# A change to a kernel

A Trainium2 kernel in raw Bass. Each change is traced through the code before it is run; then its result is given, and at the end why.

## The inputs

From the reference program:

~~~python
D_MODEL = 1024
BATCH = 1
SEQ = 256
DEPTH = 1
DEC_BATCH = 8
DEC_SEQ = 8
PAST_LEN = 2048
PAGE_SIZE = 128
MIX_WIDTH = D_MODEL
RET_WIDTH = MIX_WIDTH // 2
RET_HEADS = 4
RET_HEAD_DIM = RET_WIDTH // RET_HEADS
MLSTM_WIDTH = MIX_WIDTH - RET_WIDTH
MLSTM_HEADS = 4
MLSTM_HEAD_DIM = MLSTM_WIDTH // MLSTM_HEADS
CONV_WIDTH = 4
CHUNK = 128
ROPE_BASE = 10000.0
N_EXPERTS = 32
TOP_K = 4
D_FF = D_MODEL
SWIGLU_LIMIT = 7.0
SWIGLU_ALPHA = 1.702
EXPERT_BLOCK = 128
N_MOD = 6
EPS = 1e-6
PROJ_SIZES = (RET_WIDTH, RET_WIDTH, RET_WIDTH, RET_WIDTH, 2 * MLSTM_WIDTH, MLSTM_WIDTH, MLSTM_WIDTH, MLSTM_HEADS, MLSTM_HEADS)
PROJ_COLS = sum(PROJ_SIZES)
kernel_name = 'hybrid_retention_mlstm_moe_step'
_drawn_inputs = setup_inputs
def setup_inputs(seed: int = 0) -> dict:
    key = jax.random.key(seed)
    ks = iter(jax.random.split(key, 32))
    f32 = jnp.float32
    def nrm(shape, scale):
        return jax.random.normal(next(ks), shape, f32) * scale
    return {
        'x_prompt': nrm((BATCH, SEQ, D_MODEL), 1.0),
        'x_sample': nrm((DEC_BATCH, DEC_SEQ, D_MODEL), 1.0),
        'c_prompt': nrm((BATCH, D_MODEL), 1.0),
        'c_sample': nrm((DEC_BATCH, D_MODEL), 1.0),
        'state_ret': nrm((DEPTH, DEC_BATCH, RET_HEADS, RET_HEAD_DIM, RET_HEAD_DIM), 0.5),
        'state_mlstm_c': nrm((DEPTH, DEC_BATCH, MLSTM_HEADS, MLSTM_HEAD_DIM, MLSTM_HEAD_DIM), 0.5),
        'state_mlstm_n': nrm((DEPTH, DEC_BATCH, MLSTM_HEADS, MLSTM_HEAD_DIM), 0.5),
        'state_mlstm_m': nrm((DEPTH, DEC_BATCH, MLSTM_HEADS), 1.0),
        'state_conv': nrm((DEPTH, DEC_BATCH, CONV_WIDTH - 1, 2 * MLSTM_WIDTH), 1.0),
        'w_mod': nrm((DEPTH, D_MODEL, N_MOD * D_MODEL), 0.5 * D_MODEL ** -0.5),
        'b_mod': nrm((DEPTH, N_MOD * D_MODEL), 0.02),
        'g_mix': 1.0 + nrm((DEPTH, D_MODEL), 0.02),
        'g_ffn': 1.0 + nrm((DEPTH, D_MODEL), 0.02),
        'w_in': nrm((DEPTH, D_MODEL, PROJ_COLS), D_MODEL ** -0.5),
        'b_igate': nrm((DEPTH, MLSTM_HEADS), 0.1),
        'b_fgate': jnp.linspace(3.0, 6.0, MLSTM_HEADS, dtype=f32)[None, :] + nrm((DEPTH, MLSTM_HEADS), 0.1),
        'w_conv': nrm((DEPTH, CONV_WIDTH, 2 * MLSTM_WIDTH), CONV_WIDTH ** -0.5),
        'b_conv': nrm((DEPTH, 2 * MLSTM_WIDTH), 0.02),
        'g_ret': 1.0 + nrm((DEPTH, RET_HEADS, RET_HEAD_DIM), 0.02),
        'g_mlstm': 1.0 + nrm((DEPTH, MLSTM_HEADS, MLSTM_HEAD_DIM), 0.02),
        'w_out': nrm((DEPTH, MIX_WIDTH, D_MODEL), MIX_WIDTH ** -0.5),
        'w_router': nrm((DEPTH, D_MODEL, N_EXPERTS), D_MODEL ** -0.5),
        'b_router': nrm((DEPTH, N_EXPERTS), 0.01),
        'w_up': nrm((DEPTH, N_EXPERTS, D_MODEL, 2 * D_FF), D_MODEL ** -0.5),
        'b_up': nrm((DEPTH, N_EXPERTS, 2 * D_FF), 0.02),
        'w_down': nrm((DEPTH, N_EXPERTS, D_FF, D_MODEL), D_FF ** -0.5),
        'b_down': nrm((DEPTH, N_EXPERTS, D_MODEL), 0.02),
        'g_final': 1.0 + nrm((D_MODEL,), 0.02),
    }
def setup_inputs(seed=0):
    import zlib
    import numpy as np
    out = dict(_drawn_inputs(seed))
    spreads = {}
    factors = {'g_ffn': 3.414,
     'g_ret': 7.69,
     'g_mlstm': 8.0,
     'b_router': 5.831,
     'b_up': 8.0,
     'b_down': 33.583,
     'g_final': 9.349}
    for name, (base, spread) in spreads.items():
        noise = np.random.default_rng([zlib.crc32(name.encode()), seed]).standard_normal(out[name].shape)
        drawn = base * np.exp(spread * noise) if base else spread * noise
        out[name] = __import__('jax').numpy.asarray(drawn.astype(out[name].dtype))
    for name, factor in factors.items():
        out[name] = (out[name] * factor).astype(out[name].dtype)
    return out
~~~

## The kernel

This version passes the check below. Parts that the changes do not touch are left out, as marked.

~~~python
import numpy as np
import concourse.bass as bass
from concourse import mybir
from contextlib import ExitStack
D = 1024
KD = D // 128
SEQ, NSEQ, TS = 256, 8, 8
NTOK = SEQ + NSEQ * TS
NT = 3
ROWS = [128, 128, 64]
H = 4
HD = 128
NE = 32
# ... lines 14 to 16 left out
PAST = 2048
# ... lines 18 to 20 left out
SLOT = 4096
def log_gamma():
    return np.log1p(-np.exp2(-5.0 - np.arange(H, dtype=np.float32))).astype(np.float32)
def constant_tables():
# ... lines 25 to 43 left out
    pos = np.stack([i, i + 128, PAST + i % TS], 1).astype(f)
# ... lines 45 to 63 left out
def build(nc, a):
    F32, BF, I32, U32 = mybir.dt.float32, mybir.dt.bfloat16, mybir.dt.int32, mybir.dt.uint32
    ALU, ACT, AX = mybir.AluOpType, mybir.ActivationFunctionType, mybir.AxisListType
    X = AX.X
# ... lines 68 to 70 left out
    with ctx:
        WORDS = 53100
        mem = ctx.enter_context(nc.sbuf_tensor("mem", [128, WORDS], F32))
        psum = ctx.enter_context(nc.psum_tensor("psum", [128, 8, 512], F32))
        def at(off, *shape):
            n = int(np.prod(shape))
            assert off + n <= WORDS, (off, shape)
            v = mem[:, off:off + n]
            if len(shape) == 1:
                return v
            names = "abcd"[:len(shape)]
            return v.rearrange(f"p ({' '.join(names)}) -> p {' '.join(names)}",
                               **{k: s for k, s in zip(names, shape)})
# ... lines 84 to 123 left out
        pos = at(take(NT * 33), NT, 33)
        gate = at(take(NT * 33), NT, 33)
        route = at(take(NT * NE), NT, NE)
# ... lines 127 to 136 left out
        nmax = at(take(4), 4)
        logit = at(take(96), NT, 32)
        pexp = at(take(96), NT, 32)
# ... lines 140 to 144 left out
        hT = at(o, KD, NTOK)
# ... lines 146 to 153 left out
        bparts = at_bf(o, 3 * D)
# ... lines 155 to 158 left out
        acc = yfin; o += 3072
        o3 = o
        mo = at(o, NT, 512); rg = at(o + 1536, NT, 512); xin = at(o, NT, D); gateA = xin
        h2p = at_bf(o, 3, NT, D); o += 3072
# ... lines 163 to 167 left out
        o5 = o
        qkT = at(o, KD, NTOK); o += KD * NTOK
        rT = at(o, KD, NTOK); xnT = rT; o += KD * NTOK
        x2 = at(o5 + 296, NT, D)
        sel = at(o5 + 3368, 4, NTOK)
        xnT2 = at(o5 + 4648, KD, NTOK); lgT = at(o5 + 4648, NTOK)
        gt_ = at(o5 + 3368, 2, 512); sg = at(o5 + 4392, 2, 512); li = at(o5 + 5416, 2, 512)
        actT = at(o5 + 6440, KD, 128); yd = at(o5 + 7464, 2, 512)
        gfin = li
        assert o5 + 7464 + 1024 <= WORDS, o5 + 8488
        vaug = at(o, NT, H, HD + 1); o += NT * H * (HD + 1)
        Wm = at(o, NT, H, 128); o += 1536
# ... lines 180 to 186 stand in the diff
        sT = at(o, H, 128); cbuf = at(o, KD, 27); o += 512
        tmpB = at(o, H, 128); o += 512
        km = at(o, NT, 512); o += 1536
        gtok = at(o, NT, 8); o += 24
# ... lines 191 to 198 stand in the diff
            return tmpA.rearrange("p h j -> p (h j)")[0:n, 0:H * n]
        sems = {}
        def S(name):
            if name not in sems:
                sems[name] = ctx.enter_context(nc.semaphore(name))
            return sems[name]
        loaded = [S(f"slot{c}_loaded") for c in range(6)]
        used = [S(f"slot{c}_used") for c in range(6)]
# ... lines 207 to 217 left out
        def flat(bank0, n):
            return psum[:, bank0:bank0 + -(-n // 512), :].rearrange("p b n -> p (b n)")[:, 0:n]
        def chained(eng, name):
            n = [0]
            def step(ins):
                n[0] += 1
                ins.then_inc(S(name), 1)
                eng.wait_ge(S(name), n[0])
# ... lines 226 to 229 left out
        NCH = len(CH)
        USES = [len(range(c, NCH, 4)) if c < 4 else 0 for c in range(6)]
# ... lines 232 to 258 left out
        GROUPS = [(0, 0), (1, 0), (0, 1), (1, 1), (0, 2), (1, 2)]
        def tok(t):
            return slice(128 * t, 128 * t + ROWS[t])
        block = ctx.enter_context(nc.Block())
        @block.sync
        def _(sp):
            sp.dma_start(crow[0:1, :], a["c_prompt"]).then_inc(S("c_in"), 16)
            sp.dma_start(crow[1:9, :], a["c_sample"]).then_inc(S("c_in"), 16)
            sp.dma_start(at(C0, CW), a["tables"]).then_inc(S("tables_in"), 16)
            for n in range(2):
                sp.dma_start(slot8(n), chunk_source(CH[n])).then_inc(loaded[n], 16)
            sp.dma_start(xin[:, 0:2, :], a["x_prompt"][0].rearrange("(t p) d -> p t d", p=128)).then_inc(S("x_in"), 16)
            sp.dma_start(xin[0:64, 2, :], a["x_sample"].rearrange("b t d -> (b t) d")).then_inc(S("x_in"), 16)
            for n in range(2, NCH):
                if n >= 4:
                    sp.wait_ge(used[n % 4], n // 4)
                sp.dma_start(slot8(n % 4), chunk_source(CH[n])).then_inc(loaded[n % 4], 16)
            def expert_chunk(e, c):
                if c < 4:
                    src = a["w_up"][0][e, 256 * c:256 * (c + 1), :].rearrange("(j p) n -> p j n", p=128)
                    dst = at(c * SLOT, 2, 2 * D)
                else:
# ... lines 281 to 294 stand in the diff
                    sp.wait_ge(used[c], e + USES[c])
                    expert_chunk(e, c)
            sp.wait_ge(S("counts_ready"), 1)
            most = sp.value_load(counts_i[0:1, NE:NE + 1], min_val=0, max_val=NTOK)
            with sp.If(most > BIG_BLOCK):
                with sp.Fori(1, ROUNDS) as r:
                    with sp.Fori(0, NE) as e:
                        for c in range(6):
                            sp.wait_ge(used[c], r * NE + e + USES[c])
                            expert_chunk(e, c)
            with sp.Else():
                sp.nop()
            sp.wait_ge(S("y_out"), 16 * 2)
            sp.wait_ge(S("state_out"), 16 * STORES)
        @block.tensor
        def _(pe):
# ... lines 311 to 328 left out
            def mod_rows(name, n):
# ... lines 330 to 336 left out
                last.then_inc(used[n % 4], 1)
                pe.wait_ge(used[n % 4], n // 4 + 1)
# ... lines 339 to 359 left out
            for n in range(4, 20):
# ... lines 361 to 365 left out
                if name.startswith("mqk"):
                    for m in range(4):
# ... lines 368 to 372 left out
                        if m == 3:
                            last.then_inc(used[n % 4], 1)
                            pe.wait_ge(used[n % 4], n // 4 + 1)
# ... lines 376 to 378 left out
                else:
                    for t in range(NT):
# ... lines 381 to 391 left out
                        if t == 2:
                            last.then_inc(used[n % 4], 1)
                            pe.wait_ge(used[n % 4], n // 4 + 1)
# ... lines 395 to 427 left out
                if name == "rv":
                    for h in range(2 * H):
                        src = (rq, rk)[h // H]
# ... lines 431 to 457 left out
            def scores(g):
                kind, t = GROUPS[g]
                n = ROWS[t]
                src = qkT if kind else rT
# ... lines 462 to 468 left out
            for g, (kind, t) in enumerate(GROUPS):
                n = ROWS[t]
                w = HD + kind
                src = qkT if kind else rT
# ... lines 473 to 484 left out
                if t < 2:
                    if t == 1:
                        pe.wait_ge(S("carried"), kind + 1)
                        for h in range(H):
                            last = pe.matmul(psum[0:n, 3 + h // 2, 129 * (h % 2):129 * (h % 2) + w],
                                             src[:, h, tok(t)], Cst[:, kind, h, 0:w], start=True, stop=True)
# ... lines 491 to 496 left out
                                         kt[0:n, t, 128 * h:128 * h + 128], v, start=True, stop=True)
                    last.then_inc(S("state_done"), 1)
# ... lines 499 to 511 stand in the diff
                        if i == 0:
                            pe.wait_ge(S("carried"), 4)
# ... lines 514 to 519 left out
                        if kind:
                            last = pe.matmul(psum[:, 0, NSEQ * h:NSEQ * h + NSEQ], km[0:64, 2, 128 * h:128 * h + 128],
# ... lines 522 to 525 left out
            pe.transpose(psum[0:4, 0, 128:256], Cst[:, 1, :, HD], ident).then_inc(S("n_rows"), 1)
            pe.wait_ge(S("y_ready"), 6)
            for k in range(KD):
# ... lines 529 to 536 left out
                last.then_inc(S("proj2"), 1)
            def gate_rows(i0, n0):
                i = i0
                for t in range(NT):
                    for n in range(2):
                        pe.wait_ge(S("evac2"), i - 5)
                        for u in range(4):
                            last = pe.matmul(psum[0:ROWS[t], i % 6, 128 * u:128 * u + 128], sel[:, u, tok(t)],
                                             modr[:, n0 + n, :], start=True, stop=True)
                        last.then_inc(S("proj2"), 1)
# ... lines 547 to 550 left out
            for t in range(NT):
                for u in range(2):
                    i = 2 * t + u
                    w = take_chunk(20 + u)
# ... lines 555 to 562 stand in the diff
            pe.nop().then_inc(used[1], 1)
            gate_rows(KD + 6, 10)
            pe.wait_ge(S("xn2_ready"), 3)
            i = KD + 12
            for k in range(KD):
                pe.wait_ge(S("evac2"), i - 5)
                for t in range(NT):
                    last = pe.transpose(psum[:, i % 6, tok(t)], yfin[0:ROWS[t], t, 128 * k:128 * k + 128],
                                        ident[0:ROWS[t], 0:ROWS[t]])
                last.then_inc(S("proj2"), 1)
                i += 1
            pe.wait_ge(S("h2_ready"), 1)
            for k in range(KD):
                last = pe.matmul(psum[0:32, 6, 0:NTOK], wr[:, k, :], hT[:, k, :], start=(k == 0), stop=(k == KD - 1))
            last.then_inc(S("routerT"), 1)
# ... lines 578 to 584 stand in the diff
                last.then_inc(S("h2_rows"), 1)
            pe.wait_ge(S("lgT_ready"), 1)
            for t in range(NT):
                last = pe.transpose(psum[0:ROWS[t], 7, 32 * t:32 * t + 32], lgT[0:32, tok(t)], ident[0:32, 0:32])
            last.then_inc(S("logits"), 1)
            pe.wait_ge(S("route_ready"), 1)
            for t in range(NT):
                n = ROWS[t]
                for s in range(t):
                    pe.matmul(psum[0:n, 6, 32 * t:32 * t + 32], ones[:, 0:n], route[:, s, :], start=(s == 0), stop=False)
# ... lines 595 to 611 left out
            def up_products(slots, weights):
# ... lines 613 to 615 left out
                if slots == 64:
                    return [(psum[64 * q:64 * q + 64, lin, :], weights[:, D * lin + 512 * q:D * lin + 512 * q + 512])
                            for lin in range(2) for q in range(2)]
                return [(psum[:, b, :], weights[:, 512 * b:512 * b + 512]) for b in range(4)]
            def up(it, slots):
                for c in range(4):
                    pe.wait_ge(loaded[c], 16 * (it + USES[c] + 1))
                    w = at(c * SLOT, 2, 2 * D)
                    for j in range(2):
                        for out, moving in up_products(slots, w[:, j, :]):
# ... lines 626 to 631 stand in the diff
            def turn_activations(it, slots):
                pe.wait_ge(S("act_ready"), it + 1)
                for j in range(KD * slots // 128):
                    last = pe.transpose(flat(0, D)[:, 128 * j:128 * j + 128],
                                        gt_.rearrange("p u n -> p (u n)")[:, 128 * j:128 * j + 128], ident)
                last.then_inc(S("act_turned"), 1)
            def down(it, slots):
# ... lines 639 to 644 left out
                for c in (4, 5):
                    pe.wait_ge(loaded[c], 16 * (it + USES[c] + 1))
# ... lines 647 to 656 left out
                last[0].then_inc(used[4], 1)
                last[1].then_inc(used[5], 1)
            def scatter(it, t):
                if t < 2:
                    for u in range(2):
                        last = pe.matmul(psum[:, 6 - 2 * t + u, :], G[:, tok(t)], yd[:, u, :], start=True, stop=True)
                else:
                    for u in range(2):
                        last = pe.matmul(psum[64 * u:64 * u + 64, 6, :], G[:, tok(t)], yd[:, u, :],
                                         start=True, stop=True)
                last.then_inc(S("scattered"), 1)
# ... lines 668 to 674 stand in the diff
                pe.wait_ge(S("G_ready"), it + 1)
                pe.wait_ge(S("added"), 3 * it + 1)
# ... lines 677 to 681 left out
                pe.wait_ge(S("added"), 3 * it + 2)
                for t in range(NT):
                    n = ROWS[t]
                    last = pe.transpose(psum[:, 7, tok(t)], Pg[0:n, t, :], ident[0:n, 0:n])
                last.then_inc(S("Pg_turned"), 1)
                scatter(it, 2)
                pe.wait_ge(S("added"), 3 * it + 3)
                by_size(pe, count, lambda slots: down(it, slots))
            def last_scatter(its):
                pe.wait_ge(S("G_ready"), its + 1)
                pe.wait_ge(S("y_copied"), its + 1)
                pe.wait_ge(S("added"), 3 * its + 1)
                for t in range(NT):
                    if t == 2:
                        pe.wait_ge(S("added"), 3 * its + 2)
                    scatter(its, t)
            gather(0, None)
            with pe.Fori(0, NE) as e:
                count = pe.value_load(counts_i[0:1, bass.ds(e, 1)], min_val=0, max_val=NTOK)
                count_next = pe.value_load(counts_i[0:1, bass.ds(e + 1, 1)], min_val=0, max_val=NTOK)
                expert(0, e, e, count, count_next)
            most = pe.value_load(counts_i[0:1, NE:NE + 1], min_val=0, max_val=NTOK)
            with pe.If(most > BIG_BLOCK):
                with pe.Fori(1, ROUNDS) as r:
                    gather(r * (NE + 1), None)
                    with pe.Fori(0, NE) as e:
                        expert(r, e, r * NE + e, None, None)
                last_scatter(NE * ROUNDS)
# ... lines 710 to 712 left out
        def _(act):
            for dst, src in ((prow[0:4, :], a["w_conv"][0]), (prow[4:5, :], a["b_conv"]),
                             (prow[5:6, :], a["g_mix"]), (prow[6:7, :], a["g_ffn"]),
                             (prow[7:31, :], a["state_conv"][0].rearrange("b j n -> (b j) n"))):
                act.dma_start(dst, src).then_inc(S("params_in"), 16)
            act.dma_start(nrow[0:32, :], a["state_mlstm_n"][0].rearrange("b h d -> (b h) d")).then_inc(S("nstate_in"), 16)
            for t in range(4):
                src = a["b_mod"][0].rearrange("(n t j) -> t n j", t=4, j=128)[t]
                act.dma_start(bmod[32 * t:32 * t + 32, :, :], src.partition_broadcast(32)).then_inc(S("bmod_in"), 16)
# ... lines 722 to 733 left out
            def evac(name, pairs):
# ... lines 735 to 737 left out
                act.copy(*pairs[-1]).then_inc(S("evacuated"), 1)
# ... lines 739 to 753 left out
            def evac_modT(n):
                src = psum[:, bq(f"modT{n}"), 0:128].rearrange("p (t c) -> p t c", t=4)[:, :, 0:9]
# ... lines 756 to 763 left out
            for n in range(4, 20):
# ... lines 765 to 773 left out
                else:
                    for t in range(NT):
                        b = bq(f"{name}_{t}")
                        if name == "mv":
                            def dst(n_, c0, c1):
                                return vaug[0:n_, t, c0 // 128:c1 // 128, 0:128]
                        else:
                            def dst(n_, c0, c1):
                                return DST[name][0:n_, t, c0:c1]
                        if t < 2:
                            src = psum[:, b, :]
                            if name == "mv":
                                src = src.rearrange("p (h e) -> p h e", h=4)
                            evac(f"{name}_{t}", [(dst(128, 0, 512), src)])
                        else:
                            pairs = []
                            for u in range(2):
                                src = psum[64 * u:64 * u + 64, b, 0:256]
                                if name == "mv":
                                    src = src.rearrange("p (h e) -> p h e", h=2)
# ... lines 794 to 843 left out
            act.dma_start(a["m_p"][0], gt["mt"][127:128, 1, :]).then_inc(S("state_out"), 16)
            act.dma_start(a["m_s"][0], gt["mt"][TS - 1:64:TS, 2, :]).then_inc(S("state_out"), 16)
            act.wait_ge(S("carried"), 3)
            act.dma_start(a["ret_p"][0, 0].rearrange("h d e -> d h e"), Cst[:, 0, :, 0:HD]).then_inc(S("state_out"), 16)
            act.wait_ge(S("carried"), 4)
            act.dma_start(a["c_p"][0, 0].rearrange("h d e -> d h e"), Cst[:, 1, :, 0:HD]).then_inc(S("state_out"), 16)
# ... lines 850 to 857 stand in the diff
            act.wait_ge(S("n_copied"), 1)
            act.dma_start(a["n_s"][0].rearrange("b h d -> (b h) d"), tmpB[0:32, 0, :]).then_inc(S("state_out"), 16)
            act.dma_start(a["n_p"][0, 0], tmpB[0:4, 1, :]).then_inc(S("state_out"), 16)
# ... lines 861 to 865 left out
            def evac2(i, dst, n, cols=512):
                act.wait_ge(S("proj2"), i + 1)
                act.copy(dst, psum[0:n, i % 6, 0:cols]).then_inc(S("evac2"), 1)
# ... lines 869 to 884 left out
            for k in range(KD):
                evac2(i, xnT2[:, k, :], 128, NTOK)
# ... lines 887 to 901 stand in the diff
                last = act.activation(pexp[0:n, t, :], logit[0:n, t, :], ACT.Exp, bias=nmax[0:n, t:t + 1])
            last.then_inc(S("softmax_exp"), 1)
            def copy_gathered(i, count):
                def copy(slots):
                    act.wait_ge(S("gathered"), i + 1)
                    act.copy(xg[:, :, 0:slots], flat(4, D).rearrange("p (k s) -> p k s", k=KD)[:, :, 0:slots])\
                       .then_inc(S("xg_ready"), 1)
                by_size(act, count, copy)
            def expert(r, e, it, count, count_next):
                ig = r * (NE + 1) + e
# ... lines 912 to 916 left out
                def turned(slots):
                    n = 8 * slots
                    act.wait_ge(S("act_turned"), it + 1)
                    act.copy(actT.rearrange("p j s -> p (j s)")[:, 0:n], flat(0, n)).then_inc(S("actT_ready"), 1)
# ... lines 921 to 925 left out
                act.copy(G, psum[:, 7, 0:NTOK]).then_inc(S("G_ready"), 1)
                act.wait_ge(used[4], it + 1)
                act.wait_ge(used[5], it + 1)
                act.copy(yd.rearrange("p u n -> p (u n)"), flat(2, D)).then_inc(S("y_copied"), 1)
# ... lines 930 to 957 left out
            act.wait_ge(S("state_out"), 16 * STORES)
            act.wait_ge(S("conv_out"), 32)
        @block.gpsimd
        def _(pool):
# ... lines 962 to 971 left out
            pool.memset(vaug[:, :, :, HD:HD + 1], 1.0).then_inc(S("zeroed"), 1)
# ... lines 973 to 977 left out
            rstd(rs[:, 0:3], ss[:, 0:3], 1.0 / D).then_inc(S("rstd_ready"), 1)
            def mod_bias(n):
                pool.wait_ge(S("evacuated"), Q[f"mod{n}"] + 1)
                pool.tensor_tensor(modr[:, n, :], modr[:, n, :], bmod[:, n, :], ALU.add).then_inc(S("mod_biased"), 1)
# ... lines 982 to 993 left out
            for k in range(KD):
                last = pool.tensor_copy(cbuf[:, k, 3:27].rearrange("p (b j) -> p b j", b=NSEQ), xps[:, k, :, TS:TS + 3])
# ... lines 996 to 998 left out
            pool.wait_ge(S("projected"), Q["rg_2"] + 1)
            pool.dma_start(gnorm[:, 0, :], a["g_ret"][0].rearrange("h d -> (h d)").partition_broadcast(128)).then_inc(S("gnorm_in"), 16)
# ... lines 1001 to 1008 stand in the diff
            def mask_values(i):
                h = i % H
                v = vaug[0:64, 2, h, 0:HD] if i >= H else rv[0:64, 2, 128 * h:128 * h + 128]
                pool.tensor_tensor(vmask[0:64, :, :], v.unsqueeze(1).to_broadcast([64, NSEQ, HD]),
                                   K("seqmask")[0:64, :].unsqueeze(2).to_broadcast([64, NSEQ, HD]),
                                   ALU.mult).then_inc(S("vmask_ready"), 1)
            pool.wait_ge(S("mod_biased"), 12)
            load_state(0)
            load_state(1)
            pool.wait_ge(S("gnorm_in"), 32)
            pool.wait_ge(S("gate_act"), 2)
            for t in range(NT):
                n = ROWS[t]
# ... lines 1022 to 1027 stand in the diff
            pool.wait_ge(S("conv_out"), 32)
            mask_values(0)
            def head_rstd(g):
                pool.wait_ge(S("moments"), g + 1)
                n = ROWS[GROUPS[g][1]]
# ... lines 1033 to 1035 left out
            for i in range(1, 2 * H):
                pool.wait_ge(S("stateS_done"), i)
# ... lines 1038 to 1074 stand in the diff
            def pick_bias(e):
                col = bass.ds(e, 1) if not isinstance(e, int) else slice(e, e + 1)
                pool.tensor_copy(bsel, K("biasrow")[:, col].to_broadcast([128, 128])).then_inc(S("bsel_ready"), 1)
            pick_bias(0)
            with pool.Fori(0, NE) as e:
                expert(0, e, e)
            pool.wait_ge(S("counts_ready"), 1)
            most = pool.value_load(counts_i[0:1, NE:NE + 1], min_val=0, max_val=NTOK)
# ... lines 1083 to 1088 left out
            for t in range(NT):
                pool.wait_ge(S("squares"), 7 + t)
                n = ROWS[t]
                rstd(rs[0:n, t:t + 1], ss[0:n, t:t + 1], 1.0 / D).then_inc(S("rstd3"), 1)
        @block.vector
        def _(dve):
            step = chained(dve, "dve_step")
            TT, TSC, STT = dve.tensor_tensor, dve.tensor_scalar, dve.scalar_tensor_tensor
# ... lines 1097 to 1100 left out
            def modulate(src, coef, shift, n0, g_row, sem):
# ... lines 1102 to 1110 left out
                TT(seqs(hT), seqs(hT), cols(modT[:, n0:n0 + 8, 1:9]), ALU.add).then_inc(S(sem), 1)
# ... lines 1112 to 1154 left out
            TSC(gt["fabs"], gt["fabs"], 1.0, None, ALU.add).then_inc(S("fabs_ready"), 1)
            dve.wait_ge(S("fexp"), 2)
            STT(gt["fpre"], gt["fpre"], 0.0, gt["fabs"], ALU.min, ALU.subtract).then_inc(S("logf_ready"), 1)
# ... lines 1158 to 1202 left out
            TT(cdec[:, 1, :].rearrange("p (b h) -> p b h", h=H), m0all, mlS.rearrange("p h b -> p b h"),
               ALU.subtract).then_inc(S("exps_in"), 1)
# ... lines 1205 to 1216 left out
            for g, (kind, t) in enumerate(GROUPS):
# ... lines 1218 to 1241 left out
                def carry_samples():
                    for h in range(H):
# ... lines 1244 to 1250 stand in the diff
                        else:
                            for b in range(NSEQ):
                                STT(s0[:, b, :], s0[:, b, :], cdec[:, 1, H * b + h:H * b + h + 1], ps[:, b, :],
# ... lines 1254 to 1257 left out
                            last = TT(nh(1), nh(1), psum[:, 0, NSEQ * h:NSEQ * h + NSEQ], ALU.add)
# ... lines 1259 to 1295 left out
                TT(z, nrm[0:n], z, ALU.mult).then_inc(S("y_ready"), 1)
            dve.wait_ge(S("x2_in"), 32)
            dve.wait_ge(S("evac2"), KD + 6)
            for t in range(NT):
                n = ROWS[t]
                for u in range(2):
                    i = 2 * t + u
# ... lines 1303 to 1309 stand in the diff
                TSC(yfin[0:ROWS[t], t, :], x2[0:ROWS[t], t, :], rs[0:ROWS[t], t:t + 1], None, ALU.mult)\
# ... lines 1311 to 1334 stand in the diff
            last.then_inc(S("softmax_in"), 1)
            dve.wait_ge(S("softmax_in"), 1)
# ... lines 1337 to 1339 left out
            for k in range(4):
                for t in range(NT):
                    n = ROWS[t]
                    if k == 0:
                        last = TSC(route[0:n, t, :], K("eidx")[0:n, :], idxf[0:n, t, 0:1], None, ALU.is_equal)
                    else:
                        last = STT(route[0:n, t, :], K("eidx")[0:n, :], idxf[0:n, t, k:k + 1], route[0:n, t, :],
                                   ALU.is_equal, ALU.add)
# ... lines 1348 to 1363 stand in the diff
            step(last)
            step(TSC(pos, pos, -1.0, None, ALU.add))
# ... lines 1366 to 1374 stand in the diff
                    dve.wait_ge(S("gathered"), i)
                sl = K("slots")[:, bass.ds(r * 128, 128)] if not isinstance(r, int) else \
                    K("slots")[:, r * 128:r * 128 + 128]
                for t in range(NT):
                    n = ROWS[t]
                    last = TSC(P[0:n, t, :], sl[0:n, :], pos[0:n, t, bass.ds(e, 1)], None, ALU.is_equal)
                last.then_inc(S("P_ready"), 1)
            def expert(r, e, it, count):
                ig = r * (NE + 1) + e
# ... lines 1384 to 1393 left out
                def swiglu(slots):
# ... lines 1395 to 1399 left out
                    TSC(g_, gate_in, 7.0, None, ALU.min).then_inc(S("gate_ready"), 1)
                    TSC(l_, lin_in, 7.0, -7.0, ALU.min, ALU.max).then_inc(S("lin_clipped"), 1)
# ... lines 1402 to 1410 left out
            def add_scattered(it):
                for t in range(NT):
                    dve.wait_ge(S("scattered"), 3 * it + t + 1)
                    v = acc[:, t, :] if t < 2 else acc[:, 2, 0:512]
                    src = flat((6, 4, 6)[t], D if t < 2 else 512)
# ... lines 1416 to 1421 stand in the diff
            most = dve.value_load(counts_i[0:1, NE:NE + 1], min_val=0, max_val=NTOK)
            with dve.If(most > BIG_BLOCK):
                with dve.Fori(1, ROUNDS) as r:
                    one_hot(r, 0, r * (NE + 1))
                    with dve.Fori(0, NE) as e:
                        expert(r, e, r * NE + e, None)
                add_scattered(NE * ROUNDS)
            with dve.Else():
                add_scattered(NE)
            dve.tensor_copy(acc[0:64, 2, 512:D], acc[64:128, 2, 0:512]).then_inc(S("moe_done"), 1)
            dve.wait_ge(S("moe_done"), 1)
            for t in range(NT):
                n = ROWS[t]
                step(TT(acc[0:n, t, :], acc[0:n, t, :], gateF[0:n, t, :], ALU.mult))
                TT(x2[0:n, t, :], x2[0:n, t, :], acc[0:n, t, :], ALU.add).then_inc(S("x3_ready"), 1)
# ... lines 1437 to 1465 left out
~~~

## The check

Each version is built for the chip and then run in the instruction-level simulator with its race detector on. The run must end, and the outputs must be finite and agree with the reference within bounds. A version can fail by a data race, a semaphore race, a deadlock, NaN or inf, wrong values, a read of memory that it has not written, or a refusal by the build. The simulator fills memory that was never written with NaN and refuses most reads of bytes that still belong to an earlier tile.

## Change 1, to the kernel above

~~~diff
--- before.py
+++ after.py
@@ -180,7 +180,7 @@
         tmpA = at(o, H, 128); o += 512
         assert o <= WORDS, o
         o = 4 * SLOT
-        S0 = at(o, 2, NSEQ, HD + 1); bmod = at(o, 12, 128); o += 2 * NSEQ * (HD + 1)
+        S0_near = at(o, 2, NSEQ, HD + 1); bmod = at(o, 12, 128); o += 2 * NSEQ * (HD + 1)
         QM = at(o, 2, NSEQ, 72); QMF = at(o, 2, 576); o += 1152
         vmask = at(o, NSEQ, HD); convrow = at(o, D); lgTm = at(o, NTOK); o += 1024
         Cst = at(o, 2, H, HD + 1); o += 2 * H * (HD + 1)
@@ -191,8 +191,11 @@
         nrow = at(o, 128); o += 128
         mlS = at(o, H, NSEQ); o += 32
         assert o <= 6 * SLOT, o
-        brows = at(o5 + 4392, 3 * D)
+        brows = at(4 * SLOT, 3 * D)
+        def S0(i):
+            return S0_near[:, i] if i < 2 else at(2 * SLOT + (i - 2) * NSEQ * (HD + 1), NSEQ, HD + 1)
         SMALL, STORES = 14, 6
+        SPLIT = [(0, 0), (1, 0), (0, 1), (2, 0), (1, 1), (0, 2), (2, 1), (1, 2), (2, 2)]
         def square_view(v, n):
             return v.rearrange("p h j -> p (h j)")[0:n, 0:H * n].rearrange("p (h j) -> p h j", h=H)
         def tmpA_v(n):
@@ -281,14 +284,15 @@
                     src = a["w_down"][0][e, 512 * (c - 4):512 * (c - 3), :].rearrange("(j p) n -> p j n", p=128)
                     dst = at(c * SLOT, 4, D)
                 sp.dma_start(dst, src).then_inc(loaded[c], 16)
-            for c in (2, 3, 4, 5, 0, 1):
+            sp.wait_ge(S("S0_out"), 16 * 2 * H)
+            for c in (2, 3, 5, 0, 1, 4):
                 if c < 4:
                     sp.wait_ge(used[c], USES[c])
-                elif c == 4:
+                elif c == 5:
                     sp.wait_ge(S("y_ready"), len(GROUPS))
                     sp.wait_ge(S("state_out"), 16 * STORES)
-                    for u in range(2):
-                        sp.wait_ge(S(f"S0_out{u}"), 16 * H)
+                else:
+                    sp.wait_ge(S("bias_split"), 1)
                 expert_chunk(0, c)
             with sp.Fori(1, NE) as e:
                 for c in range(6):
@@ -499,13 +503,13 @@
                 else:
                     for h in range(H):
                         i = kind * H + h
-                        pe.wait_ge(S(f"S0_in{i % 2}"), 16 * (i // 2 + 1))
+                        pe.wait_ge(S(f"S0_in{i}"), 16)
                         if kind:
                             pe.wait_ge(S("ncol_ready"), h + 1)
                         pe.wait_ge(S("qmask_ready"), i + 1)
                         for b in range(NSEQ):
                             last = pe.matmul(psum[0:64, 3 + h // 2, 129 * (h % 2):129 * (h % 2) + w],
-                                             QMF[:, i % 2, 64 * b:64 * b + 64], S0[:, i % 2, b, 0:w],
+                                             QMF[:, i % 2, 64 * b:64 * b + 64], S0(i)[:, b, 0:w],
                                              start=(b == 0), stop=(b == NSEQ - 1))
                         last.then_inc(S("inter_done"), 1)
                         pe.wait_ge(S("vmask_ready"), i + 1)
@@ -555,8 +559,13 @@
                     if i >= 2:
                         pe.wait_ge(S("residual"), i - 1)
                     for k in range(KD):
-                        last = pe.matmul(psum[0:ROWS[t], 6 + u, :], hT[:, k, tok(t)], w[:, k, :],
-                                         start=(k == 0), stop=(k == KD - 1))
+                        if t < 2:
+                            last = pe.matmul(psum[:, 6 + u, :], hT[:, k, tok(t)], w[:, k, :],
+                                             start=(k == 0), stop=(k == KD - 1))
+                            continue
+                        for v in range(2):
+                            last = pe.matmul(psum[64 * v:64 * v + 64, 6 + u, 0:256], hT[:, k, tok(t)],
+                                             w[:, k, 256 * v:256 * v + 256], start=(k == 0), stop=(k == KD - 1))
                     last.then_inc(S("outproj"), 1)
             pe.wait_ge(S("outproj"), 6)
             pe.nop().then_inc(used[0], 1)
@@ -578,7 +587,7 @@
             for t in range(NT):
                 pe.wait_ge(S("evac2"), KD * 2 + 12)
                 if t == 2:
-                    pe.wait_ge(S("rest"), 1)
+                    pe.wait_ge(S("rest0"), 1)
                 for k in range(KD):
                     b = 2 * (t % 2) + k // 4
                     last = pe.transpose(psum[0:ROWS[t], b, 128 * (k % 4):128 * (k % 4) + 128], hT[:, k, tok(t)], ident)
@@ -626,6 +635,7 @@
                             last = pe.matmul(out, xg[:, 2 * c + j, 0:slots], moving,
                                              start=(c == 0 and j == 0), stop=False)
                     last.then_inc(used[c], 1)
+                pe.wait_ge(S("bsel_ready"), it + 1)
                 for out, moving in up_products(slots, bparts[:, 0:2 * D]):
                     last = pe.matmul(out, bsel[:, 0:slots], moving, start=False, stop=True)
                 last.then_inc(S("up_done"), 1)
@@ -668,7 +678,6 @@
             def expert(r, e, it, count, count_next):
                 ig = r * (NE + 1) + e
                 pe.wait_ge(S("xg_ready"), ig + 1)
-                pe.wait_ge(S("bsel_ready"), it + 1)
                 pe.wait_ge(S("y_copied"), it + 1)
                 by_size(pe, count, lambda slots: up(it, slots))
                 gather(ig + 1, count_next)
@@ -850,8 +859,8 @@
             for i in range(2 * H):
                 act.wait_ge(S("carriedS"), i + 1)
                 dst = a["c_s"] if i >= H else a["ret_s"]
-                act.dma_start(dst[0][:, i % H].rearrange("b d e -> d b e"), S0[:, i % 2, :, 0:HD])\
-                   .then_inc(S(f"S0_out{i % 2}"), 16)
+                act.dma_start(dst[0][:, i % H].rearrange("b d e -> d b e"), S0(i)[:, :, 0:HD])\
+                   .then_inc(S("S0_out"), 16)
             act.wait_ge(S("n_rows"), 1)
             act.copy(tmpB[0:32, 0, :], psum[0:32, 0, 0:128])
             act.copy(tmpB[0:4, 1, :], psum[0:4, 0, 128:256]).then_inc(S("n_copied"), 1)
@@ -887,15 +896,15 @@
                 i += 1
             act.wait_ge(S("routerT"), 1)
             act.copy(lgT[0:32, :], psum[0:32, 6, 0:NTOK]).then_inc(S("lgT_ready"), 1)
-            for t in range(NT):
-                n = ROWS[t]
-                act.wait_ge(S("h2_rows"), t + 1)
-                b = 2 * (t % 2)
-                act.copy(h2p[0:n, 0, t, :], psum[0:n, b:b + 2, :].rearrange("p b n -> p (b n)")).then_inc(S("part"), 1)
-                act.wait_ge(S("rest"), 2 * t + 1)
-                act.copy(h2p[0:n, 1, t, :], yfin[0:n, t, :]).then_inc(S("part"), 1)
-                act.wait_ge(S("rest"), 2 * t + 2)
-                act.copy(h2p[0:n, 2, t, :], yfin[0:n, t, :]).then_inc(S("part"), 1)
+            for t, part in SPLIT:
+                n = ROWS[t]
+                if part == 0:
+                    act.wait_ge(S("h2_rows"), t + 1)
+                    src = flat(2 * (t % 2), D)[0:n]
+                else:
+                    act.wait_ge(S(f"rest{part - 1}"), t + 1)
+                    src = yfin[0:n, t, :]
+                act.copy(h2p[0:n, part, t, :], src).then_inc(S(f"part{part}"), 1)
             act.wait_ge(S("softmax_in"), 1)
             for t in range(NT):
                 n = ROWS[t]
@@ -1001,8 +1010,8 @@
             pool.dma_start(gnorm[:, 1, :], a["g_mlstm"][0].rearrange("h d -> (h d)").partition_broadcast(128)).then_inc(S("gnorm_in"), 16)
             def load_state(i):
                 src = a["state_mlstm_c"] if i >= H else a["state_ret"]
-                pool.dma_start(S0[:, i % 2, :, 0:HD], src[0][:, i % H].rearrange("b d e -> d b e"))\
-                    .then_inc(S(f"S0_in{i % 2}"), 16)
+                pool.dma_start(S0(i)[:, :, 0:HD], src[0][:, i % H].rearrange("b d e -> d b e"))\
+                    .then_inc(S(f"S0_in{i}"), 16)
             def mask_queries(i):
                 q = (qkT if i >= H else rT)[:, i % H, SEQ:NTOK].rearrange("p (b t) -> p b t", b=NSEQ)
                 pool.tensor_copy(QM[:, i % 2, :, 0:TS], q).then_inc(S("qmask_ready"), 1)
@@ -1022,6 +1031,10 @@
                 pool.tensor_tensor(rg[0:n, t, :], rg[0:n, t, :], gnorm[0:n, 0, :], ALU.mult)
                 last = pool.tensor_tensor(mo[0:n, t, :], mo[0:n, t, :], gnorm[0:n, 1, :], ALU.mult)
             last.then_inc(S("gates_scaled"), 1)
+            for c in (2, 3):
+                pool.wait_ge(used[c], USES[c])
+            for i in range(2, 2 * H):
+                load_state(i)
             pool.wait_ge(S("evacuated"), Q["rT7"] + 1)
             mask_queries(0)
             mask_queries(1)
@@ -1038,37 +1051,38 @@
                 mask_values(i)
                 if i >= 2:
                     mask_queries(i)
-                    pool.wait_ge(S(f"S0_out{i % 2}"), 16 * (i // 2))
-                    load_state(i)
                 if i >= H:
-                    pool.wait_ge(S(f"S0_in{i % 2}"), 16 * (i // 2 + 1))
-                    pool.tensor_copy(S0[:, i % 2, :, HD:HD + 1],
+                    pool.wait_ge(S(f"S0_in{i}"), 16)
+                    pool.tensor_copy(S0(i)[:, :, HD:HD + 1],
                                      nT[:, 0, :].rearrange("p (b h) -> p b h", h=H)[:, :, i - H:i - H + 1])\
                         .then_inc(S("ncol_ready"), 1)
                 if i == H:
                     head_rstd(4)
             head_rstd(5)
+            pool.wait_ge(S("y_ready"), len(GROUPS))
+            pool.wait_ge(S("state_out"), 16 * STORES)
+            pool.wait_ge(S("S0_out"), 16 * 2 * H)
+            for q in range(4):
+                pool.dma_start(brows[32 * q:32 * q + 32, 0:2 * D], a["b_up"][0]).then_inc(S("brows_in"), 16)
+                pool.dma_start(brows[32 * q:32 * q + 32, 2 * D:3 * D], a["b_down"][0]).then_inc(S("brows_in"), 16)
             pool.wait_ge(S("squares"), 6)
             rstd(rs[:, 0:3], ss[:, 3:6], 1.0 / D).then_inc(S("rstd_ready"), 1)
             pool.wait_ge(S("residual"), 6)
             pool.wait_ge(S("rstd_ready"), 2)
             step(pool.memset(h2p[64:128, :, 2, :], 0.0))
-            pool.wait_ge(S("h2_ready"), 1)
+            pool.wait_ge(S("brows_in"), 16 * 8)
+            pool.wait_ge(S("proj2"), KD + 12)
+            step(pool.tensor_copy(bparts, brows))
+            step(pool.tensor_tensor(brows[64:128, :], brows[64:128, :], bparts[64:128, :], ALU.subtract))
             pool.wait_ge(S("h2_rows"), NT)
-            pool.wait_ge(S("logits"), 1)
             pool.memset(G, 0.0)
             pool.memset(yd, 0.0)
             pool.memset(P, 0.0).then_inc(S("P_zero"), 1)
             pool.wait_ge(S("P_zero"), 1)
-            for q in range(4):
-                pool.dma_start(brows[32 * q:32 * q + 32, 0:2 * D], a["b_up"][0]).then_inc(S("brows_in"), 16)
-                pool.dma_start(brows[32 * q:32 * q + 32, 2 * D:3 * D], a["b_down"][0]).then_inc(S("brows_in"), 16)
-            pool.wait_ge(S("brows_in"), 16 * 8)
-            step(pool.tensor_copy(bparts, brows))
-            step(pool.tensor_tensor(brows[64:128, :], brows[64:128, :], bparts[64:128, :], ALU.subtract))
             step(pool.tensor_copy(bparts[64:128, :], brows[64:128, :]))
             step(pool.tensor_tensor(brows[96:128, :], brows[96:128, :], bparts[96:128, :], ALU.subtract))
-            step(pool.tensor_copy(bparts[96:128, :], brows[96:128, :]))
+            pool.tensor_copy(bparts[96:128, :], brows[96:128, :]).then_inc(S("bias_split"), 1)
+            pool.wait_ge(S("bias_split"), 1)
             def expert(r, e, it):
                 pool.wait_ge(used[4], it + 1)
                 pick_bias(e + 1)
@@ -1244,7 +1258,7 @@
                         i = kind * H + h
                         dve.wait_ge(S("stateS_done"), i + 1)
                         ps = psum[:, 5:7, :].rearrange("p a (b e) -> p (a b) e", e=HD)
-                        s0 = S0[:, i % 2, :, 0:HD]
+                        s0 = S0(i)[:, :, 0:HD]
                         if kind == 0:
                             dec = float(np.exp(lg[h] * np.float32(TS)))
                             last = STT(s0, s0, dec, ps, ALU.mult, ALU.add)
@@ -1303,7 +1317,13 @@
                     dve.wait_ge(S("outproj"), i + 1)
                     xs = x2[0:n, t, 512 * u:512 * u + 512]
                     ga = gateA[0:n, t, 512 * u:512 * u + 512]
-                    step(TT(ga, psum[0:n, 6 + u, :], ga, ALU.mult))
+                    if t < 2:
+                        step(TT(ga, psum[0:n, 6 + u, :], ga, ALU.mult))
+                    else:
+                        for v in range(2):
+                            gv = ga[:, 256 * v:256 * v + 256]
+                            last = TT(gv, psum[64 * v:64 * v + 64, 6 + u, 0:256], gv, ALU.mult)
+                        step(last)
                     TT(xs, xs, ga, ALU.add).then_inc(S("residual"), 1)
             dve.wait_ge(S("rstd_ready"), 2)
             for t in range(NT):
@@ -1311,24 +1331,27 @@
                     .then_inc(S("xn2_ready"), 1)
             dve.wait_ge(S("evac2"), 2 * KD + 12)
             modulate(xnT2, coefF, None, 24, 6, "h2_ready")
-            for t in range(NT):
-                n = ROWS[t]
-                b = 2 * (t % 2)
-                dve.wait_ge(S("part"), 3 * t + 1)
-                r = yfin[0:n, t, :]
-                TT(r, psum[0:n, b:b + 2, :].rearrange("p b n -> p (b n)"), h2p[0:n, 0, t, :], ALU.subtract)\
-                    .then_inc(S("rest"), 1)
-                dve.wait_ge(S("part"), 3 * t + 2)
-                TT(r, r, h2p[0:n, 1, t, :], ALU.subtract).then_inc(S("rest"), 1)
+            def leave_rest(t, part):
+                n = ROWS[t]
+                dve.wait_ge(S(f"part{part}"), t + 1)
+                rest = yfin[0:n, t, :]
+                before = rest if part else flat(2 * (t % 2), D)[0:n]
+                TT(rest, before, h2p[0:n, part, t, :], ALU.subtract).then_inc(S(f"rest{part}"), 1)
+            leave_rest(0, 0)
+            leave_rest(1, 0)
+            leave_rest(0, 1)
             dve.wait_ge(S("logits"), 1)
             for t in range(NT):
                 n = ROWS[t]
                 TT(logit[0:n, t, :], psum[0:n, 7, 32 * t:32 * t + 32], brout[0:n, :], ALU.add)\
                     .then_inc(S("dve_r"), 1)
+            leave_rest(2, 0)
+            leave_rest(1, 1)
             dve.wait_ge(S("dve_r"), NT)
             for t in range(NT):
                 last = dve.max(top8[0:ROWS[t], t, :], logit[0:ROWS[t], t, :])
             step(last)
+            leave_rest(2, 1)
             for t in range(NT):
                 dve.max_index(idx8[0:ROWS[t], t, :], top8[0:ROWS[t], t, :], logit[0:ROWS[t], t, :])
                 last = TSC(nmax[0:ROWS[t], t:t + 1], top8[0:ROWS[t], t, 0:1], -1.0, None, ALU.mult)
@@ -1348,16 +1371,8 @@
                 if k < 3:
                     step(last)
             last.then_inc(S("route_ready"), 1)
-            dve.wait_ge(S("route_ready"), 1)
-            dve.wait_ge(S("softmax_exp"), 1)
-            for t in range(NT):
-                n = ROWS[t]
-                step(TT(pexp[0:n, t, :], pexp[0:n, t, :], route[0:n, t, :], ALU.mult))
-                step(dve.reduce_sum(nmax[0:n, t:t + 1], pexp[0:n, t, :], X))
-                step(dve.reciprocal(nmax[0:n, t:t + 1], nmax[0:n, t:t + 1]))
-                step(TSC(gate[0:n, t, 0:NE], pexp[0:n, t, :], nmax[0:n, t:t + 1], None, ALU.mult))
+            step(dve.memset(pos, 0.0))
             dve.wait_ge(S("places"), 1)
-            step(dve.memset(pos, 0.0))
             for t in range(NT):
                 n = ROWS[t]
                 last = TT(pos[0:n, t, 0:NE], psum[0:n, 6, 32 * t:32 * t + 32], route[0:n, t, :], ALU.mult)
@@ -1366,9 +1381,6 @@
             step(dve.tensor_copy(counts[:, 0:NE], psum[:, 6, 96:128]))
             step(dve.reduce_max(counts[:, NE:NE + 1], counts[:, 0:NE], X))
             dve.tensor_copy(counts_i, counts).then_inc(S("counts_ready"), 1)
-            dve.wait_ge(S("part"), 3 * NT)
-            dve.memset(acc, 0.0).then_inc(S("added"), 1)
-            dve.wait_ge(S("added"), 1)
             dve.wait_ge(S("P_zero"), 1)
             def one_hot(r, e, i):
                 if not isinstance(i, int) or i > 0:
@@ -1416,6 +1428,18 @@
                     TT(v, v, src, ALU.add).then_inc(S("added"), 1)
                 dve.wait_ge(S("added"), 3 * it + 4)
             one_hot(0, 0, 0)
+            dve.wait_ge(S("route_ready"), 1)
+            dve.wait_ge(S("softmax_exp"), 1)
+            for t in range(NT):
+                n = ROWS[t]
+                step(TT(pexp[0:n, t, :], pexp[0:n, t, :], route[0:n, t, :], ALU.mult))
+                step(dve.reduce_sum(nmax[0:n, t:t + 1], pexp[0:n, t, :], X))
+                step(dve.reciprocal(nmax[0:n, t:t + 1], nmax[0:n, t:t + 1]))
+                step(TSC(gate[0:n, t, 0:NE], pexp[0:n, t, :], nmax[0:n, t:t + 1], None, ALU.mult))
+            for part in range(3):
+                dve.wait_ge(S(f"part{part}"), NT)
+            dve.memset(acc, 0.0).then_inc(S("added"), 1)
+            dve.wait_ge(S("added"), 1)
             with dve.Fori(0, NE) as e:
                 count = dve.value_load(counts_i[0:1, bass.ds(e, 1)], min_val=0, max_val=NTOK)
                 expert(0, e, e, count)
~~~

### Trace

1. The hunks, in order.
 - Layout: `S0` becomes a function. i<2 stays near at word 16384; i=2..7 go to 8192 plus 1032 words each. `brows` moves to word 16384. `SPLIT` is new.
 - SP: the expert-0 load order is 2,3,5,0,1,4. `S0_out` is waited first and `bias_split` gates slot 4.
 - PE: one `S0_in{i}` per state. Out-projection t=2 is split over partition halves. `rest0` replaces `rest`. The `bsel_ready` wait moves into `up`.
 - ACT: a single `S0_out`; h2 parts are made in `SPLIT` order on `part0..2`.
 - Pool: all far states are loaded early. `brows` loads come early and `bparts` is filled after `proj2` reaches KD+12. The `h2_ready` and `logits` waits go.
 - DVE: `s0`, split residual, `leave_rest`, `memset(pos)` before `places`, and the gates plus the part waits plus `memset(acc)` moved below `one_hot(0, 0, 0)`.

2. Far states: 8192 + 6*1032 = 14384, inside slots 2 and 3 (8192..16384). Who else holds those bytes? Chunks 18 and 19 are the last in these slots. With 22 chunks (12 modulation, 8 projection, 2 output), USES is 6,6,5,5. Pool waits `used[c], USES[c]` for c in (2, 3) before `load_state(i)`, so PE is finished there. SP refills them only after `sp.wait_ge(S("S0_out"), 16 * 2 * H)` = 128, which is exactly 8 stores of 16.

3. Do other readers of a state finish before its store? PE issues the inter matmuls before the state matmuls, and the Trainium skill's TensorE page says matmuls complete in program order. `stateS_done` i+1 gates DVE, and `carriedS` gates the store. Column HD is written by Pool for i=4..7 only, matching `w = HD + kind`, and PE waits `ncol_ready, h + 1`. Each load has its own semaphore at 16, so no two DMAs fill one count.

4. Could the new Pool wait on `used` deadlock? PE must reach chunk 19 without any later Pool product. Those later products include `qmask_ready`, `vmask_ready` and head rstds, consumed in the group loop after the projections. The printed lines give no cycle.

5. `brows` spans 16384..19456, over near S0 (to 18448) and QM (to 19600), not over vmask. Pool waits `y_ready` 6, `state_out` 96 and `S0_out` 128 before the DMAs. `y_ready` 6 follows the last QMF matmuls. SP's slot 4 waits `bias_split`, which sits on the last copy reading `brows`; earlier copies are stepped. Slot 5 (20480 up) waits `y_ready` and `state_out`, covering Cst.

6. `bparts` is 3072 bf16 = 1536 words, and its neighbour in memory is in unprinted lines. The count KD+12 is 8 plus two `gate_rows` of 6, so it marks the last read of `modr`, also 12*128 = 1536 words, consistent with that alias. Pool's `rstd_ready` 2 comes before this wait.

7. Removed Pool waits: `h2_ready` and `logits`. `h2_rows` NT is after `h2_ready` on PE, so the first is implied. `logits` protected lgT (o5+4648). The memset of `yd` is at o5+7464..8488, clear of it; `brows` has left that area. The places of G and P are not printed.

8. Out-projection t=2: v=0 writes partitions 0..63, v=1 writes 64..127, both columns 0..255 of bank 6+u. Do the interleaved `start` flags hurt? The skill's PSUM page limits the clear to the bank times the quadrants written; these are quadrants 0-1 and 2-3, so neither clears the other. DVE reads PSUM at partition 64 with one SBUF input at 0. The two-SBUF-input hazard needs two SBUF inputs; only `gv` is in SBUF. Shapes are 64x256 throughout. `step(last)` covers both in-order halves.

9. `SPLIT` by hand. ACT: (0,0),(1,0),(0,1),(2,0),(1,1),(0,2),(2,1),(1,2),(2,2). DVE: (0,0),(1,0),(0,1), logits, (2,0),(1,1), max, (2,1). In each part, t runs 0,1,2, so counts t+1 name the right tile. PE's t=2 transposes reuse banks 0,1 after `rest0` 1, which follows both ACT's and DVE's reads of t=0. ACT (0,2) needs `rest1` 1, made before the `logits` wait; ACT (2,1) needs `rest0` 3 and PE's logits need only `lgT_ready`, already given. No deadlock.

10. `bsel_ready` now comes directly before the only `bsel` and `bparts` reads, so it still orders both. `memset(pos)` is stepped before its first TT. nmax is rewritten only after `softmax_exp`.

11. The moved DVE waits: before, `dve.wait_ge(S("part"), 3 * NT)` and `softmax_exp` both preceded `one_hot(0, 0, 0)`, whose `then_inc(S("P_ready"), 1)` releases the first gather. So `P_ready` 1 implied that all nine h2p pieces were written. Who orders them now? Before `P_ready` 1, DVE waits `part0` 3 (leave_rest(2,0)) and `part1` 3 (leave_rest(2,1)), `logits`, `places`, `P_zero`.

12. `part1` 3 is ACT's seventh copy, so (0,2) is complete by ACT's FIFO. The eighth and ninth, `h2p[:, 2, 1, :]` and `h2p[0:64, 2, 2, :]`, follow it, and (2,2) even waits for `rest1` 3, which DVE gives in leave_rest(2,1). After that DVE never waits for ACT until `softmax_exp` and `part{part}`, both below `one_hot`. `part2` is waited nowhere else in print.

13. Does PE get it elsewhere? Its printed waits before `gather(0, None)` are `lgT_ready` (ACT before any split), `rest0` and `route_ready` (DVE, without part2). `xg_ready`, an ACT product, comes after the gather. The gather body and its waits are in unprinted, unchanged lines; a wait there on the old `part` would never be met, since nothing increments it now. In the printed code `P_ready` was the edge for h2p, and it no longer carries it. `added` is waited for scatter only.

14. Other uses of the released order: `acc` aliases yfin, and its memset still waits all of `part0..2` NT. Up-products overwrite banks 0..3 after `xg_ready` 1, an ACT copy queued behind the splits, so that stays closed.

15. Weighing: state loads, bias rows, split projection and split counts all close. What remains is PE's first gather reading the third bf16 part of tiles 1 and 2 against ACT's last two copies, with no edge in print. DVE's many routing steps make the late order unlikely in time, but a detector that goes by ordering should report it. The unprinted gather lines are the main doubt. The forecast is a data race on h2p.

Verdict before the run: it fails with a data race (chance of passing: 29 in 100).

### Result

The version failed with a data race.

~~~text
RaceCondition: Single-core race (core 0)
READ(mem) without proper synchronization with prior op WRITE(mem) which is Activation instruction #201, but this READ is only synchronized with Activation instructions through #200.
Prior Instruction I-2911 : ACT TensorCopy wait:S[rest1]>=2 out=[dt.bfloat16@mem_set+80778:[[106200, 128], [1, 1024]]] in=[dt.float32@mem_set+34757:[[53100, 128], [1, 1024]]]  update:S[part2]++1
Current Instruction I-1629 :  PE Matmult out=[dt.float32@psum_set+2048:[[4096, 128], [1, 128]]] in=[dt.bfloat16@mem_set+61994:[[106200, 128], [1, 128]], dt.bfloat16@mem_set+80778:[[106200, 128], [1, 128]]] start_tensor_calc=False stop_tensor_calc=False tile_size=(128, 128) tile_position=(0, 0) 
~~~

## Trying a fix

Steps 11 to 13 found it: Activation #201, waiting `rest1` 2, is the eighth copy, into `h2p[:, 2, 1, :]`. `P_ready` carries only #200, the seventh, to the bank 4 Matmult. PE must wait `part2` 3 before the first gather; a wait there leaves DVE's reordering intact.

~~~diff
--- before.py
+++ after.py
@@ -705,4 +705,5 @@
                         pe.wait_ge(S("added"), 3 * its + 2)
                     scatter(its, t)
+            pe.wait_ge(S("part2"), NT)
             gather(0, None)
             with pe.Fori(0, NE) as e:
~~~

`part2` reaches 3 on ACT's ninth and last split copy, so the wait covers (1,2) and (2,2) and, in ACT's order, every earlier piece. It cannot deadlock: the ninth copy needs `rest1` 3, which DVE gives after `logits`, and PE has signalled `logits` before this point. The remaining risk is a hidden race behind the first, for instance where G, P or xg alias the routing tiles in left-out lines after the moved waits. Chance of passing: 80 in 100.

The patched version passed the check.

The run confirms that the `part2` wait closes the race and brings no deadlock in the check; the patched version was not run on a chip. The patch cures the fault: each increment sits on its copy. It gives up only the overlap of the first gather's matmuls with ACT's last split copies, and keeps DVE's new order. The aliasing of G, P or xg that the forecast named, a guess at left-out lines, did not show.

## Why change 1 failed

A reader on one engine is ordered after a writer on another only through semaphores, as the Trainium skill's architecture page says. Before the change, DVE waited for all nine `part` counts, and only then did `one_hot(0, 0, 0)` signal `P_ready`, so that signal vouched for h2p. Without the edge a chip could gather stale bytes into wrong values; DVE's routing work may usually hide it (not run).

The trace in hindsight. The forecast was right, and steps 11 to 13 decided it. Step 13 is false in "`added` is waited for scatter only": `pe.wait_ge(S("added"), 3 * it + 3)` stands directly before `down`. None of those waits precedes `gather(0, None)`, so the finding stands. Its list of PE's printed waits before that gather is also short: `evac2` and `h2_ready`, among others, stand there too, but none of them covers a split copy. Step 10's "the only `bsel` and `bparts` reads" goes beyond the print: the up products read columns 0 to 2 * D of `bparts`, and the `b_down` columns must be read in left-out lines, presumably in `down`, which PE runs after `up`, so the ordering would hold there too. Step 13 also rested on the left-out gather body; the result settles that no wait there covers the eighth copy. The ninth copy is not named in the message, but the wait for `part2` at 3 covers it too. Step 9 is short in "PE's logits need only `lgT_ready`": PE's t=2 transposes, which stand before the logits, also wait for `rest0` at 1, but DVE gives that before it waits for `logits`, so no cycle follows. Step 4's freedom from a cycle rested partly on left-out lines; the patched version passed.

To carry over. When a wait is moved below an instruction that signals another engine, list every producer that signal vouched for, and check that the receiver still learns of each one, especially when the producer's order changes too.
